# A change to a kernel

A Trainium2 kernel in Tile. Each change is traced through the code before it is run; then its result is given, and at the end why.

## The inputs

From the reference program:

~~~python
D_MODEL = 1024
BATCH = 1
SEQ = 256
DEPTH = 2
N_EVEN = (DEPTH + 1) // 2
N_ODD = DEPTH // 2
A_WIDTH = D_MODEL // 2
A_GROUP = 128
A_GROUPS = A_WIDTH // A_GROUP
A_CHUNK = 128
LN_EPS = 1e-5
B_WIDTH = D_MODEL // 2
B_HEAD = 64
B_HEADS = B_WIDTH // B_HEAD
LORA_W = 64
LORA_A = 64
LORA_G = 128
GN_EPS = 64e-5
SHIFT_W = 3 * B_WIDTH + LORA_W + LORA_A + LORA_G
EVEN_IN = 2 * A_WIDTH + SHIFT_W
C_HEAD = 64
C_HEADS = D_MODEL // C_HEAD
C_PATTERNS = ((128, 1), (512, 4), (2048, 16))
Q_BLOCK = 128
NEG_INF = -1e30
D_FF = 2816
CONV_WIDTH = 3
RMS_EPS = 1e-6
kernel_name = "hybrid_gmlp_rwkv7_dilated_attn_convffn"
_drawn_inputs = setup_inputs
def setup_inputs(seed: int = 0) -> dict:
    key = jax.random.key(seed)
    cnt = [0]
    def nk():
        cnt[0] += 1
        return jax.random.fold_in(key, cnt[0])
    def nrm(shape, scale):
        return scale * jax.random.normal(nk(), shape, jnp.float32)
    def gain(shape):
        return 1.0 + 0.02 * jax.random.normal(nk(), shape, jnp.float32)
    def unif(shape, lo, hi):
        return jax.random.uniform(nk(), shape, jnp.float32, lo, hi)
    D, E, O = D_MODEL, N_EVEN, N_ODD
    return {
        "x": nrm((BATCH, SEQ, D), 1.0),
        "ev_norm": gain((E, D)),
        "ev_w_in": nrm((E, D, EVEN_IN), D ** -0.5),
        "ev_ln_g": gain((E, A_WIDTH)),
        "ev_ln_b": nrm((E, A_WIDTH), 0.02),
        "ev_w_s": nrm((E, A_GROUPS, A_CHUNK, A_CHUNK), A_CHUNK ** -0.5),
        "ev_b_s": gain((E, A_GROUPS, A_CHUNK)),
        "ev_mu": unif((E, SHIFT_W), 0.0, 1.0),
        "ev_w0": unif((E, B_WIDTH), -6.5, -1.5),
        "ev_w2": nrm((E, LORA_W, B_WIDTH), 0.5 * LORA_W ** -0.5),
        "ev_a0": nrm((E, B_WIDTH), 0.1),
        "ev_a2": nrm((E, LORA_A, B_WIDTH), 0.5 * LORA_A ** -0.5),
        "ev_g2": nrm((E, LORA_G, B_WIDTH), LORA_G ** -0.5),
        "ev_k_k": 0.85 + nrm((E, B_WIDTH), 0.02),
        "ev_k_a": gain((E, B_WIDTH)),
        "ev_r_k": nrm((E, B_HEADS, B_HEAD), 0.1),
        "ev_gn_g": gain((E, B_WIDTH)),
        "ev_gn_b": nrm((E, B_WIDTH), 0.02),
        "ev_w_out": nrm((E, D, D), D ** -0.5),
        "od_norm": gain((O, D)),
        "od_w_qkv": nrm((O, D, 3 * D), D ** -0.5),
        "od_w_out": nrm((O, D, D), D ** -0.5),
        "ff_norm": gain((DEPTH, D)),
        "ff_w_up": nrm((DEPTH, D, 2 * D_FF), D ** -0.5),
        "ff_conv_w": nrm((DEPTH, CONV_WIDTH, 2 * D_FF), CONV_WIDTH ** -0.5),
        "ff_conv_b": nrm((DEPTH, 2 * D_FF), 0.02),
        "ff_w_down": nrm((DEPTH, D_FF, D), D_FF ** -0.5),
        "final_norm": gain((D,)),
    }
def setup_inputs(seed=0):
    import zlib
    import numpy as np
    out = dict(_drawn_inputs(seed))
    spreads = {}
    factors = {'ev_ln_g': 6.948,
     'ev_ln_b': 6.322,
     'ev_b_s': 4.773,
     'ev_w2': 8.0,
     'ev_a0': 3.987,
     'ev_k_k': 8.0,
     'ev_k_a': 8.0,
     'ev_gn_g': 8.0,
     'ev_gn_b': 8.0,
     'od_norm': 8.0,
     'ff_norm': 3.467,
     'ff_conv_b': 3.478,
     'final_norm': 2.739}
    for name, (base, spread) in spreads.items():
        noise = np.random.default_rng([zlib.crc32(name.encode()), seed]).standard_normal(out[name].shape)
        drawn = base * np.exp(spread * noise) if base else spread * noise
        out[name] = __import__('jax').numpy.asarray(drawn.astype(out[name].dtype))
    for name, factor in factors.items():
        out[name] = (out[name] * factor).astype(out[name].dtype)
    return out
~~~

## The kernel

This version passes the check below.

~~~python
import math
import numpy as np
import concourse.bass as bass
import concourse.tile as tile
from concourse import mybir
F32 = mybir.dt.float32
F32R = mybir.dt.float32r
I32 = mybir.dt.int32
AF = mybir.ActivationFunctionType
OP = mybir.AluOpType
PSUM = bass.MemoryType.PSUM
DRAM = bass.MemoryType.DRAM
D = 1024
T = 256
KT = 8
FF = 2816
FT = 22
HD = 64
NEG = -1e30
DECAY = math.exp(-0.5)
LAT = dict(lora=4500, k0=6000, k1=6000, pow0=4000, pow1=4000, ab0=1950, ab1=1950, r0=3000, r1=3000, v0=1400, v1=1400, inv0=22000, inv1=22000, lev0=2000, lev1=2000, ch0=1100, ch1=1100, sqo0=510, sqo1=510, gn0=5000, gn1=5000, ln=5000, ya=4400)
RAT = dict(lora=1.0, prod0=1.0, prod1=1.0, v0=1.0, v1=1.0, lev0=0.4, lev1=0.4, ch0=0.3, ch1=0.3)
PRI = 100
ORDER = ("k0", "r0", "k1", "r1", "v0", "v1")
PART = dict(r0=0, r1=2, k0=4, k1=6, v0=8, v1=10)
_PC = {}
_n = 0
for _k, _w in (("ev_norm", 8), ("ff_norm0", 8), ("od_norm", 8), ("ff_norm1", 8), ("final_norm", 8),
               ("mu", 14), ("w0", 4), ("a0", 4), ("k_k", 4), ("k_a", 4), ("r_k", 4), ("gn_g", 4), ("gn_b", 4), ("ln_g", 4), ("ln_b", 4)):
    _PC[_k] = _n
    _n += _w
NPC = _n
for _k, _w in (("cw00", 44), ("cw01", 44), ("cw02", 44), ("cw10", 44), ("cw11", 44), ("cw12", 44),
               ("cb0", 44), ("cb1", 44)):
    _PC[_k] = _n
    _n += _w
NPA = _n
_CC = {}
_n = 0
for _k, _w in (("ident", 128), ("ones", 1), ("nhalf", 16), ("ind", 2), ("reset", 256), ("cmask", 128), ("cent", 64), ("blk", 128),
               ("oneb", 128), ("tri", 128), ("abias", 384)):
    _CC[_k] = _n
    _n += _w
NCC = _n
NCE, NCL = _CC["reset"], _CC["oneb"]
def _consts():
    c = np.zeros((128, NCC), np.float32)
    def put(k, a):
        c[:, _CC[k]:_CC[k] + a.shape[1]] = a
    p = np.arange(128)[:, None]
    put("ident", np.eye(128, dtype=np.float32))
    put("cent", (p % 64 == np.arange(64)[None]) - 1.0 / 64)
    t = np.arange(64)[None]
    put("cmask", np.concatenate([(p % 64 < t), (p % 64 <= t)], 1))
    put("reset", np.broadcast_to((np.arange(256)[None] % 64 != 0), (128, 256)))
    q = np.arange(128)[None]
    put("blk", (p // 64 == q // 64))
    put("ind", (p // 64 == np.arange(2)[None]))
    put("ones", np.ones((128, 1)))
    put("nhalf", np.full((128, 16), -0.5))
    put("oneb", np.ones((128, 128)))
    put("tri", (p <= q))
    def mult(n):
        return ((n >= 0) & (n <= 128)).astype(int) + ((n >= 0) & (n % 4 == 0)) + ((n >= 0) & (n % 16 == 0))
    n = np.concatenate([p - q, 128 + p - np.arange(256)[None]], 1)
    m = mult(n)
    put("abias", np.where(m > 0, 8.0 * np.log(np.maximum(m, 1)), NEG))
    ci = np.zeros((128, 3 * 64), np.int32)
    s = np.arange(128)[:, None] % 64
    ci[:, 0:64] = (s // 32 == t // 32) & (s % 32 >= 16) & (t % 32 < 16)
    ci[:, 64:128] = (s // 32 == t // 32) & (s % 32 < 16) & (t % 32 >= 16)
    ci[:, 128:192] = (s < 32) & (t >= 32)
    return c, ci
def _pack(w, cols):
    k = w.shape[0] // 128
    return w[:, cols].reshape(k, 128, len(cols)).transpose(1, 0, 2)
def _piece_cols(order):
    return [np.arange(a, a + n) for a, n in order]
def layout(inp):
    f = {k: np.asarray(v) for k, v in inp.items()}
    o = {}
    o["xT"] = f["x"][0].T.reshape(KT, 128, T).transpose(1, 0, 2)
    w = f["ev_w_in"][0]
    base = 1024
    pieces = []
    for t0 in [12, 13] + [PART[x] + i for x in ORDER for i in range(2)]:
        pieces.append(_pack(w, np.arange(base + 128 * t0, base + 128 * t0 + 128)).reshape(128, -1))
    for i in range(4):
        pieces.append(_pack(w, np.arange(128 * i, 128 * i + 128)).reshape(128, -1))
    for c in range(2):
        for h in range(2):
            pieces.append(_pack(w[512 * h:512 * h + 512], np.arange(512 + 256 * c, 768 + 256 * c)).reshape(128, -1))
    o["w_in"] = np.stack(pieces)
    w = f["ev_w_out"][0]
    o["ev_wo"] = np.stack([_pack(w[512 * h:512 * h + 512], np.arange(256 * c, 256 * c + 256)).reshape(128, -1)
                           for h in range(2) for c in range(4)])
    w = f["od_w_qkv"][0]
    pieces = []
    for c in range(4):
        for h in range(2):
            pieces.append(_pack(w[512 * h:512 * h + 512], np.arange(2048 + 256 * c, 2304 + 256 * c)).reshape(128, -1))
    for j in range(8):
        for b in (0, 1024):
            pieces.append(_pack(w, np.arange(b + 128 * j, b + 128 * j + 128)).reshape(128, -1))
    o["w_qkv"] = np.stack(pieces)
    w = f["od_w_out"][0]
    o["od_wo"] = np.stack([_pack(w, np.arange(128 * c, 128 * c + 128)).reshape(128, -1) for c in range(8)])
    for l in range(2):
        w = f["ff_w_up"][l]
        o[f"w_up{l}"] = np.stack([_pack(w, np.arange(b + 128 * i, b + 128 * i + 128)).reshape(128, -1)
                                  for i in range(FT) for b in (0, FF)])
        w = f["ff_w_down"][l]
        o[f"w_dn{l}"] = np.stack([_pack(w, np.arange(128 * c, 128 * c + 128)).reshape(128, -1) for c in range(8)])
    pc = [f["ev_norm"][0], f["ff_norm"][0], f["od_norm"][0], f["ff_norm"][1], f["final_norm"], f["ev_mu"][0],
          f["ev_w0"][0], f["ev_a0"][0], f["ev_k_k"][0], f["ev_k_a"][0], f["ev_r_k"][0].reshape(-1),
          f["ev_gn_g"][0], f["ev_gn_b"][0], f["ev_ln_g"][0], f["ev_ln_b"][0]]
    pc += [f["ff_conv_w"][l, t] for l in range(2) for t in range(3)]
    pc += [f["ff_conv_b"][l] for l in range(2)]
    o["pcol"] = np.concatenate([a.reshape(-1, 128).T for a in pc], 1)
    o["lora"] = np.concatenate([np.concatenate([f["ev_w2"][0], f["ev_a2"][0]], 0), f["ev_g2"][0]], 1)
    o["wsT"] = f["ev_w_s"][0].transpose(2, 0, 1)
    o["b_s"] = f["ev_b_s"][0].reshape(1, -1)
    o["cst"], o["csti"] = _consts()
    return {k: np.ascontiguousarray(v) for k, v in o.items()}
def body(nc, tc, A, out):
    from contextlib import ExitStack
    ctx = ExitStack()
    V, S, G, PE, SP = nc.vector, nc.scalar, nc.gpsimd, nc.tensor, nc.sync
    cpool = ctx.enter_context(tc.tile_pool(name="cpool", bufs=1))
    wpool = ctx.enter_context(tc.tile_pool(name="wpool", bufs=1))
    act = ctx.enter_context(tc.tile_pool(name="act", bufs=1))
    sm = ctx.enter_context(tc.tile_pool(name="sm", bufs=2))
    ps = ctx.enter_context(tc.tile_pool(name="ps", bufs=1, space=PSUM))
    dr = ctx.enter_context(tc.tile_pool(name="dr", bufs=1, space=DRAM))
    def mm(o, l, r, start=True, stop=True):
        PE.matmul(o, l, r, start=start, stop=stop)
    def tt(o, a, b, op, eng=None):
        (eng or V).tensor_tensor(o, a, b, op)
    R = act.tile([128, KT, T], F32, name="R")
    pc = cpool.tile([128, NPA], F32, name="pc")
    warm = cpool.tile([128, 2], F32, name="warm")
    G.memset(warm, 0.0)
    S.dma_start(pc[:, :NPC], A["pcol"][:, :NPC])
    S.activation(warm[:, 0:1], warm[:, 1:2], AF.Copy)
    cst = cpool.tile([128, NCC], F32, name="cst")
    csti = cpool.tile([128, 192], I32, name="csti")
    def C(k, n):
        return cst[:, _CC[k]:_CC[k] + n]
    def P(k, i=0):
        return pc[:, _PC[k] + i:_PC[k] + i + 1]
    ident, ones = C("ident", 128), C("ones", 1)
    omu = cpool.tile([128, 14], F32, name="omu")
    V.tensor_scalar(omu, pc[:, _PC["mu"]:_PC["mu"] + 14], -1.0, 1.0, op0=OP.mult, op1=OP.add)
    oka = cpool.tile([128, 4], F32, name="oka")
    V.tensor_scalar(oka, pc[:, _PC["k_a"]:_PC["k_a"] + 4], -1.0, 1.0, op0=OP.mult, op1=OP.add)
    DN = ((0, 8), (8, 7), (15, 7))
    AHEAD = 2
    plan, made = [], []
    for i in range(18):
        plan.append((A["w_in"][i], KT, 128))
    plan += [(A["w_in"][i], 4, 256) for i in range(18, 22)]
    plan += [(A["ev_wo"][i], 4, 256) for i in range(8)]
    def plan_ffn(l):
        for i in range(2 * FT):
            plan.append((A[f"w_up{l}"][i], KT, 128))
        for d in range(KT):
            for k0, kn in DN:
                plan.append((A[f"w_dn{l}"][d][:, 128 * k0:128 * (k0 + kn)], kn, 128))
    plan_ffn(0)
    plan += [(A["w_qkv"][i], 4, 256) for i in range(8)]
    plan += [(A["w_qkv"][i], KT, 128) for i in range(8, 24)]
    plan += [(A["od_wo"][i], KT, 128) for i in range(8)]
    plan_ffn(1)
    used = [0]
    def piece():
        i = used[0]
        used[0] += 1
        while len(made) < min(len(plan), i + 1 + AHEAD):
            made.append(make_piece(*plan[len(made)]))
        w, made[i] = made[i], None
        return w
    def make_piece(src, k, n):
        sz = k * n
        raw = wpool.tile([128, 1024], F32, name="raw", tag="raw", bufs=5)
        hi = wpool.tile([128, 1024], F32R, name="whi", tag="whi", bufs=3)
        lo = wpool.tile([128, 1024], F32R, name="wlo", tag="wlo", bufs=3)
        step = sz if made else sz // 4
        for e in range(0, sz, step):
            c = slice(e, e + step)
            if not made:
                i = e // step
                SP.dma_start(R[:, 2 * i:2 * i + 2], A["xT"][:, 2 * i:2 * i + 2])
            SP.dma_start(raw[:, c], src[:, c])
            if not made:
                for j in (2 * i, 2 * i + 1):
                    norm_hilo(X, "ev_norm", j)
            S.activation(hi[:, c], raw[:, c], AF.Copy)
            tt(lo[:, c], raw[:, c], hi[:, c].bitcast(F32), OP.subtract)
        return (hi[:, :sz].rearrange("p (k n) -> p k n", k=k), lo[:, :sz].rearrange("p (k n) -> p k n", k=k))
    def split(hi, lo, src):
        S.activation(hi, src, AF.Copy)
        tt(lo, src, hi.bitcast(F32), OP.subtract)
    def mm3(o, w, wk, ncol, x, xk, start, stop):
        wh, wl = w[0][:, wk, ncol], w[1][:, wk, ncol]
        xh, xl = x[0][:, xk], x[1][:, xk]
        mm(o, wh, xh, start, False)
        mm(o, wh, xl, False, False)
        mm(o, wl, xh, False, stop)
    def norm_hilo(x, gname, k):
        S.activation(x[0][:, k], R[:, k], AF.Copy, scale=P(gname, k))
        V.scalar_tensor_tensor(x[1][:, k], R[:, k], P(gname, k), x[0][:, k].bitcast(F32), op0=OP.mult, op1=OP.subtract)
    def norm_tile(n, x, gname, k):
        S.activation(x[0][:, k], R[:, k], AF.Copy, scale=P(gname, k))
        V.scalar_tensor_tensor(x[1][:, k], R[:, k], P(gname, k), x[0][:, k].bitcast(F32), op0=OP.mult, op1=OP.subtract)
        norm_sq(n, k)
    def norm_sq(n, k):
        if k == 0:
            S.activation(n["acc"], R[:, k], AF.Square)
        else:
            sq = sm.tile([128, T], F32, name="sq", tag="sq", bufs=3)
            S.activation(sq, R[:, k], AF.Square)
            tt(n["acc"], n["acc"], sq, OP.add, G)
    def norm_new():
        return {"acc": sm.tile([128, T], F32, name="sqacc", tag="sqacc", bufs=2)}
    def rsq(dst, src, mulc, addc, op1=OP.add):
        n = dst.shape[-1] if len(dst.shape) == 2 else None
        V.tensor_scalar(dst, src, mulc, addc, op0=OP.mult, op1=op1)
        G.tensor_tensor(dst, dst, C("nhalf", 16)[:, :dst.shape[1]], OP.pow)
    def norm_stats(n):
        p1 = ps.tile([128, 512], F32, name="pst", tag="m", bufs=5)
        for b in range(2):
            mm(p1[:, b:b + 1], n["acc"][:, 128 * b:128 * b + 128], ones)
        rs = sm.tile([128, 2], F32, name="rs", tag="rs", bufs=2)
        rsq(rs, p1[:, 0:2], 1.0 / D, 1e-6)
        n["rs"] = rs
    def norm_rows(n):
        rs = n["rs"]
        p2 = ps.tile([128, 512], F32, name="prb", tag="m", bufs=5)
        for b in range(2):
            mm(p2[:, 128 * b:128 * b + 128], rs[:, b:b + 1].to_broadcast([128, 128]), ident)
        rb = sm.tile([128, T], F32, name="rb", tag="rb", bufs=2)
        V.tensor_copy(rb, p2[:, 0:T])
        n["rb"] = rb
        n["rb2"] = rb[:, None, :].to_broadcast([128, 2, T])
    def gps():
        return ps.tile([128, 2, T], F32, name="pg", tag="g", bufs=3)
    def mps():
        return ps.tile([128, 512], F32, name="pm", tag="m", bufs=5)
    def gemm_fm(o, x):
        for g in range(2):
            w = piece()
            for k in range(KT):
                mm3(o[:, g], w, k, slice(0, 128), x, k, k == 0, k == KT - 1)
                yield 327
    def gemm_tm(o, x):
        ws = [piece(), piece()]
        for b in range(2):
            sl = slice(128 * b, 128 * b + 128)
            for k in range(KT):
                wh, wl = ws[k // 4][0][:, k % 4], ws[k // 4][1][:, k % 4]
                mm(o[:, b], x[0][:, k, sl], wh, k == 0, False)
                mm(o[:, b], x[0][:, k, sl], wl, False, False)
                mm(o[:, b], x[1][:, k, sl], wh, False, k == KT - 1)
                yield 327
    def run(g):
        for _ in g:
            pass
    X = [act.tile([128, KT, T], F32R, name=f"x{i}") for i in "hl"]
    def out_tile(n, gname, d, psrc):
        tt(R[:, d], R[:, d], psrc, OP.add)
        if gname is None:
            norm_sq(n, d)
            S.activation(R[:, d], R[:, d], AF.Copy, scale=P("final_norm", d))
        else:
            norm_tile(n, X, gname, d)
    def layer_even(nxt):
        pool = tc.tile_pool(name="ev", bufs=1)
        ev = pool.__enter__()
        order = tc.manual_schedule(engines={mybir.EngineType.PE})
        order.__enter__()
        n = norm_new()
        def t2(name, dt=F32, tag="t2"):
            return ev.tile([128, 2, T], dt, name=name, tag=tag, bufs=8 if tag == "t2" else 2)
        def t4(name):
            return ev.tile([128, 1024], F32, name=name, tag="t4", bufs=5)
        def chunks(x):
            return x.rearrange("p a (c t) -> p (a c) t", c=4)
        lora = t4("lora")
        L = ev.tile([128, 2, T], F32, name="L")
        DD = ev.tile([128, 16, 65], F32, name="DD")
        gate, r_, v_ = [ev.tile([128, 4, T], F32, name=x) for x in ("gate", "r_", "v_")]
        WR = ev.tile([128, 2, 16, 192], F32, name="WR")
        BK = ev.tile([128, 16, 192], F32, name="BK")
        SV = ev.tile([128, 2, 4, 4, 64], F32, name="SV")
        blkr = ev.tile([128, 4, 128], F32, name="blkr")
        kx = [t2(f"k{h}", tag="k") for h in range(2)]
        XTs = [None, None]
        YB = [None, None]
        scrA = dr.tile([2, 16, 4160], F32, name="scrA")
        scrX = dr.tile([2, 2, 16, 4160], F32, name="scrX")
        when, pre = {}, {}
        clock = [0.0]
        def grid(m, p):
            return m[8 * p:8 * p + 8, 0:4096].rearrange("g (s t) -> s g t", t=64)
        def diag(m):
            return m.rearrange("g x -> (g x)").rearrange("(m y) -> m y", y=1040)[:, 0:1024].rearrange("m (i z) -> m i z", z=64)[:, :, 0:16]
        def mixed(o, dsts, mis):
            pr = ev.tile([128, 2, T + 1], F32, name="praw", tag="praw", bufs=2)
            G.memset(pr[:, :, 0:1], 0.0)
            tt(pr[:, :, 1:T + 1], o, n["rb2"], OP.mult)
            for g in range(2):
                t = sm.tile([128, T], F32, name="pt", tag="pt", bufs=2)
                S.activation(t, pr[:, g, 0:T], AF.Copy, scale=P("mu", mis[g]))
                V.scalar_tensor_tensor(dsts[g], pr[:, g, 1:T + 1], omu[:, mis[g]:mis[g] + 1], t, op0=OP.mult, op1=OP.add)
        def projections():
            o = gps()
            g1 = gemm_fm(o, X)
            yield next(g1)
            SP.dma_start(cst[:, :NCE], A["cst"][:, :NCE])
            for k in range(KT):
                norm_sq(n, k)
            yield from g1
            norm_stats(n)
            jobs = []
            for nm in ORDER:
                h = int(nm[1])
                dst = {"k": kx[h], "r": r_[:, 2 * h:2 * h + 2], "v": v_[:, 2 * h:2 * h + 2]}[nm[0]]
                jobs.append((nm, [dst[:, 0], dst[:, 1]], PART[nm]))
            for i, (nm, dst, mi) in enumerate(jobs):
                o2 = gps()
                g2 = gemm_fm(o2, X)
                if i == 0:
                    SP.dma_start(lora[:, 0:512], A["lora"][:, 0:512])
                    SP.dma_start(cst[:, NCE:NCL], A["cst"][:, NCE:NCL])
                    SP.dma_start(lora[:, 512:1024], A["lora"][:, 512:1024])
                    for _ in range(5):
                        yield next(g2)
                    norm_rows(n)
                    mixed(o, [L[:, 0], L[:, 1]], [12, 13])
                    when["lora"] = clock[0]
                yield from g2
                mixed(o2, dst, [mi, mi + 1])
                when[nm] = clock[0]
                if i == 2:
                    zero = t4("zero")
                    G.memset(zero, 0.0)
                    zf = scrX.rearrange("h w g x -> (h w g x)")
                    for z0 in range(0, 64 * 4160, 128 * 1024):
                        zn = min(128 * 1024, 64 * 4160 - z0)
                        S.dma_start(zf[z0:z0 + zn].rearrange("(a b) -> a b", a=128), zero[:, 0:zn // 128])
                    SP.dma_start(cst[:, NCL:], A["cst"][:, NCL:])
                    SP.dma_start(csti, A["csti"])
                    SP.dma_start(pc[:, NPC:], A["pcol"][:, NPC:])
            u = t4("u").rearrange("p (g t) -> p g t", g=4)
            vt = t4("vt").rearrange("p (b c) -> p b c", b=2)
            bw = t4("bw").rearrange("p (b g t) -> p b g t", b=2, g=4)
            bs_, wst = bw[:, 0], bw[:, 1]
            G.dma_start(bs_.rearrange("p g t -> p (g t)"),
                        bass.AP(tensor=A["b_s"].tensor, offset=A["b_s"].offset, ap=[[0, 128], [1, 512]]))
            G.dma_start(wst, A["wsT"])
            tt(wst, wst, C("tri", 128)[:, None, :].to_broadcast([128, 4, 128]), OP.mult)
            for h in range(2):
                o = gps()
                yield from gemm_fm(o, X)
                tt(u[:, 2 * h:2 * h + 2], o, n["rb2"], OP.mult)
            pp = mps()
            mm(pp, C("oneb", 128), wst.rearrange("p g t -> p (g t)"))
            for g in range(4):
                V.scalar_tensor_tensor(bs_[:, g], pp[:, 128 * g:128 * g + 128], P("ln_b", g), bs_[:, g], op0=OP.mult, op1=OP.add)
            yield 865
            for c in range(2):
                o = gps()
                yield from gemm_tm(o, X)
                for b in range(2):
                    S.activation(vt[:, b, 256 * c:256 * c + 256], o[:, b], AF.Copy, scale=n["rs"][:, b:b + 1])
            st = sm.tile([128, 2, 6], F32, name="st", tag="st", bufs=1)
            mv = sm.tile([128, 2, 2], F32, name="mv", tag="mv", bufs=1)
            rl = sm.tile([128, 2], F32, name="rl", tag="rl", bufs=1)
            for b in range(2):
                V.bn_stats(st[:, b], vt[:, b])
                V.bn_aggr(mv[:, b], st[:, b])
            rsq(rl, mv[:, :, 1], 1.0, 1e-5)
            for b in range(2):
                V.tensor_scalar(vt[:, b], vt[:, b], mv[:, b, 0:1], rl[:, b:b + 1], op0=OP.subtract, op1=OP.mult)
            yield ("lat", LAT["ln"])
            for b in range(2):
                pp = mps()
                for g in range(4):
                    mm(pp[:, 128 * g:128 * g + 128], vt[:, b, 128 * g:128 * g + 128], wst[:, g])
                bs = slice(128 * b, 128 * b + 128)
                mx = sm.tile([128, 4, 128], F32, name="mxd", tag="b2", bufs=1)
                for g in range(4):
                    V.scalar_tensor_tensor(mx[:, g], pp[:, 128 * g:128 * g + 128], P("ln_g", g), bs_[:, g], op0=OP.mult, op1=OP.add)
                tt(u[:, :, bs], mx, u[:, :, bs], OP.mult)
                split(X[0][:, 0:4, bs], X[1][:, 0:4, bs], u[:, :, bs])
                yield 872
            yield ("lat", LAT["ya"])
            for c in range(4):
                w = piece()
                o = gps()
                for g in range(2):
                    for k in range(4):
                        mm3(o[:, g], w, k, slice(128 * g, 128 * g + 128), X, k, k == 0, k == 3)
                        yield 327
                tt(R[:, 2 * c:2 * c + 2], R[:, 2 * c:2 * c + 2], o, OP.add)
        cm = C("cmask", 128)
        AX = mybir.AxisListType.X
        def stream(h):
            js = (2 * h, 2 * h + 1)
            jsl = slice(2 * h, 2 * h + 2)
            g8 = slice(8 * h, 8 * h + 8)
            k_ = kx[h]
            if h == 0:
                yield ("need", "lora", LAT["lora"])
                S.activation(L[0:64, 0], L[0:64, 0], AF.Tanh)
                S.activation(L[:, 1], L[:, 1], AF.Sigmoid)
                for i in range(2):
                    pre[i] = t2("sig"), t2("a")
                for j in range(4):
                    cs = slice(128 * j, 128 * j + 128)
                    sig, a = pre[j // 2]
                    pw = mps()
                    mm(pw[:, 0:T], lora[0:64, cs], L[0:64, 0])
                    S.activation(sig[:, j % 2], pw[:, 0:T], AF.Sigmoid, bias=P("w0", j))
                    mm(pw[:, T:2 * T], lora[64:128, cs], L[64:128, 0])
                    S.activation(a[:, j % 2], pw[:, T:2 * T], AF.Sigmoid, bias=P("a0", j))
                    yield ("pe", 870, 0, RAT["lora"])
                G.memset(DD[:, :, 0:1], 1.0)
                when["pre"] = clock[0]
            yield ("need", "pre", 0)
            sig, a = pre[h]
            cum, DI = t2("cum"), t2("DI")
            for i in range(2):
                V.tensor_tensor_scan(cum[:, i], C("reset", 256), sig[:, i], 0.0, op0=OP.mult, op1=OP.add)
            S.activation(DD[:, g8, 1:65], chunks(cum), AF.Exp, scale=-DECAY)
            S.activation(DI, cum, AF.Exp, scale=DECAY)
            yield ("need", f"k{h}", LAT[f"k{h}"])
            sqk, rne, kd, ad = t2("sqk"), t2("rne"), t2("kd"), t2("ad")
            rn = sm.tile([128, 8], F32, name="rn", tag="rn", bufs=2)
            for i, j in enumerate(js):
                S.activation(sqk[:, i], k_[:, i], AF.Square, scale=P("k_k", j))
            pk = mps()
            pkv = pk[:, 0:8].rearrange("p (b h) -> p b h", b=2)
            for i in range(2):
                for b in range(2):
                    mm(pkv[:, b, 2 * i:2 * i + 2], sqk[:, i, 128 * b:128 * b + 128], C("ind", 2))
            V.tensor_scalar(rn, pk[:, 0:8], 1e-24, None, op0=OP.max)
            G.tensor_tensor(rn, rn, C("nhalf", 16)[:, 0:8], OP.pow)
            rnef = rne.rearrange("p a t -> p (a t)")
            S.copy(rnef.rearrange("p (a t) -> p a t", t=64), rn[:, :, None].to_broadcast([128, 8, 64]))
            for i, j in enumerate(js):
                V.scalar_tensor_tensor(chunks(kd[:, i:i + 1]), chunks(k_[:, i:i + 1]), P("k_k", j), DD[:, 4 * j:4 * j + 4, 0:64], op0=OP.mult, op1=OP.mult)
            tt(ad, a, DI, OP.mult)
            for i, j in enumerate(js):
                V.scalar_tensor_tensor(ad[:, i], ad[:, i], P("k_k", j), k_[:, i], op0=OP.mult, op1=OP.mult)
                S.activation(a[:, i], a[:, i], AF.Identity, scale=P("k_a", j), bias=oka[:, j:j + 1])
            tt(k_, k_, a, OP.mult)
            tt(BK[:, g8, 64:128], chunks(k_), chunks(DI), OP.mult)
            for p in range(2):
                q = slice(64 * p, 64 * p + 64)
                tt(WR[q, p, g8, 128:192], ident[q, 64 * p:64 * p + 64][:, None, :].to_broadcast([64, 8, 64]),
                   DD[q, g8, 64:65].to_broadcast([64, 8, 64]), OP.mult)
            yield ("pe", 860, LAT[f"pow{h}"], 0)
            pb_ = mps()
            for i in range(2):
                for b in range(2):
                    e0 = 256 * b + 128 * i
                    mm(pb_[:, T * i + 128 * b:T * i + 128 * b + 128], rnef[:, e0:e0 + 128], ident)
            pbc = pb_.rearrange("p (a t) -> p a t", t=64)
            for p in range(2):
                q = slice(64 * p, 64 * p + 64)
                tt(WR[q, p, g8, 0:64], chunks(kd[q]), pbc[q], OP.mult)
            for p in range(2):
                q = slice(64 * p, 64 * p + 64)
                V.scalar_tensor_tensor(BK[q, g8, 128 * p:128 * p + 64], chunks(ad[q]), -1.0, pbc[q], op0=OP.mult, op1=OP.mult)
            yield ("pe", 872, LAT[f"ab{h}"], 0)
            yield ("need", f"r{h}", LAT[f"r{h}"])
            for p in range(2):
                q = slice(64 * p, 64 * p + 64)
                tt(WR[q, p, g8, 64:128], chunks(r_[q, jsl]), DD[q, g8, 1:65], OP.mult)
            for p in range(2):
                q, o_ = slice(64 * p, 64 * p + 64), slice(64 - 64 * p, 128 - 64 * p)
                for g in range(4 * h, 4 * h + 4):
                    pp = mps()
                    g2 = slice(2 * g, 2 * g + 2)
                    for i in range(2):
                        mm(pp[:, 192 * i:192 * i + 192], BK[q, 2 * g + i, 64 * p:64 * p + 128], WR[q, p, 2 * g + i, :])
                    pv = pp[:, 0:384].rearrange("p (i n) -> p i n", i=2)
                    tt(BK[q, g2, 0:128], pv[q, :, 0:128], cm[q][:, None, :].to_broadcast([64, 2, 128]), OP.mult)
                    tt(WR[o_, p, g2, 0:128], pv[o_, :, 0:128], cm[o_][:, None, :].to_broadcast([64, 2, 128]), OP.mult)
                    S.activation(BK[q, g2, 128:192], pv[q, :, 128:192], AF.Copy)
                    S.activation(WR[o_, p, g2, 128:192], pv[o_, :, 128:192], AF.Copy)
                    yield ("pe", 646, 0, RAT[f"prod{h}"])
                S.dma_start(grid(scrA[h], p), BK[q, g8, 0:64])
            yield ("mark",)
            at = ev.tile([64, 16, 16], F32, name="at", tag="at", bufs=1)
            S.dma_start(at, diag(scrA[h]))
            xx = ev.tile([64, 2, 16, 16], F32, name="xx", tag="xx", bufs=1)
            tmp = ev.tile([64, 512], F32, name="ftmp", tag="ftmp", bufs=1)
            G.memset(xx[:, 0], 0.0)
            xf = xx[:, 0].rearrange("p i j -> p (i j)")
            G.memset(xf[:, 0:256:17], 1.0)
            x_ = xx[:, 0]
            def blocks8(ap, lo, sizes):
                return bass.AP(tensor=ap.tensor, offset=ap.offset + lo, ap=[list(ap.ap[0]), [136, 2]] + sizes)
            for i in range(1, 8):
                tv = tmp[:, 0:2 * i * i].rearrange("p (b j m) -> p b j m", b=2, j=i)
                tt(tv, blocks8(x_, 0, [[1, i], [16, i]]), blocks8(at, i, [[0, i], [16, i]]), OP.mult)
                V.tensor_reduce(blocks8(x_, 16 * i, [[1, i]]), tv, axis=AX, op=OP.add)
            tv = tmp.rearrange("p (k j l) -> p k j l", k=8, j=8)
            z8 = ev.tile([64, 8, 8], F32, name="z8", tag="z8", bufs=1)
            tt(tv, at[:, 0:8, 8:16].rearrange("p l k -> p k l")[:, :, None, :].to_broadcast([64, 8, 8, 8]),
               x_[:, 0:8, 0:8].rearrange("p l j -> p j l")[:, None, :, :].to_broadcast([64, 8, 8, 8]), OP.mult)
            V.tensor_reduce(z8, tv, axis=AX, op=OP.add)
            tt(tv, x_[:, 8:16, 8:16][:, :, None, :].to_broadcast([64, 8, 8, 8]),
               z8.rearrange("p k j -> p j k")[:, None, :, :].to_broadcast([64, 8, 8, 8]), OP.mult)
            V.tensor_reduce(x_[:, 8:16, 0:8], tv, axis=AX, op=OP.add)
            XT = t4(f"XT{h}").rearrange("p (w g t) -> p w g t", w=2, g=8)
            S.dma_start(diag(scrX[h, 0]), xx[:, 0])
            V.tensor_copy(xx[:, 1], xx[:, 0].rearrange("p i j -> p j i"))
            S.dma_start(diag(scrX[h, 1]), xx[:, 1])
            for w in range(2):
                for p in range(2):
                    S.dma_start(XT[64 * p:64 * p + 64, w], grid(scrX[h, w], p))
            yield ("need", f"v{h}", LAT[f"v{h}"])
            for p in range(2):
                G.memset(SV[64 * p:64 * p + 64, p, jsl, 0, :], 0.0)
            pp = mps()
            for g in range(8):
                j, c = 2 * h + g // 4, g % 4
                for p in range(2):
                    q, o_ = slice(64 * p, 64 * p + 64), slice(64 - 64 * p, 128 - 64 * p)
                    mm(pp[o_, 64 * g:64 * g + 64], v_[q, j, 64 * c:64 * c + 64], C("cent", 64)[q])
                if g % 4 == 3:
                    yield ("pe", 648, 0, RAT[f"v{h}"])
            pv = pp.rearrange("p (j c n) -> p j c n", j=2, c=4)
            for p in range(2):
                o_ = slice(64 - 64 * p, 128 - 64 * p)
                S.copy(SV[o_, p, jsl], pv[o_])
            pg = mps()
            for i, j in enumerate(js):
                mm(pg[:, T * i:T * i + T], lora[:, 512 + 128 * j:640 + 128 * j], L[:, 1])
            S.copy(gate[:, jsl], pg.rearrange("p (a b) -> p a b", a=2))
            yield ("pe", 870, 0, RAT[f"v{h}"])
            for j in js:
                V.tensor_scalar(blkr[:, j], C("blk", 128), P("r_k", j), None, op0=OP.mult)
            tt(r_[:, jsl], r_[:, jsl], k_, OP.mult)
            pp = mps()
            for i, j in enumerate(js):
                mm(pp[:, T * i:T * i + T], blkr[:, j], r_[:, j])
            tt(v_[:, jsl], v_[:, jsl], pp.rearrange("p (a b) -> p a b", a=2), OP.mult)
            for j in js:
                S.activation(v_[:, j], v_[:, j], AF.Identity, bias=P("gn_b", j))
            tt(v_[:, jsl], v_[:, jsl], gate[:, jsl], OP.mult)
            for j in js:
                S.activation(gate[:, j], gate[:, j], AF.Copy, scale=P("gn_g", j))
            yield ("pe", 870, 0, RAT[f"v{h}"])
            yield ("after", "prod", LAT[f"inv{h}"])
            XI, TI = XT[:, 0], XT[:, 1]
            YI = chunks(t2("YI"))
            def each(l, r):
                pp = mps()
                for g in range(8):
                    for p in range(2):
                        q = slice(64 * p, 64 * p + 64)
                        mm(pp[q, 64 * g:64 * g + 64], l[q, g], r[q, g])
                return pp.rearrange("p (g t) -> p g t", g=8)
            def mk(i):
                return csti[:, 64 * i:64 * i + 64][:, None, :].to_broadcast([128, 8, 64])
            At = BK[:, g8, 0:64]
            S.copy(YI, each(At, XI))
            yield ("pe", 1300, LAT[f"lev{h}"], RAT[f"lev{h}"])
            px = each(TI, YI)
            yield ("pe", 1300, 0, RAT[f"lev{h}"])
            pt = each(YI, TI)
            V.copy_predicated(XI, mk(0), px)
            V.copy_predicated(TI, mk(1), pt)
            yield ("pe", 1300, LAT[f"lev{h}"], RAT[f"lev{h}"])
            S.copy(YI, each(At, XI))
            yield ("pe", 1300, LAT[f"lev{h}"], RAT[f"lev{h}"])
            V.copy_predicated(TI, mk(2), each(YI, TI))
            yield ("pe", 1300, LAT[f"lev{h}"], RAT[f"lev{h}"])
            oT = t2("oT")
            YB[h] = [t2(f"yb{i}", F32R) for i in "hl"]
            def heads():
                for j in js:
                    for p in range(2):
                        yield j, p, slice(64 * p, 64 * p + 64), slice(64 * (j - 2 * h), 64 * (j - 2 * h) + 64)
            for c in range(4):
                pw = mps()
                for j, p, q, e in heads():
                    mm(pw[q, e], WR[:, p, 4 * j + c, 0:64], SV[:, p, j, c])
                w0 = sm.tile([128, 128], F32, name="w0t", tag="w0t", bufs=3)
                V.tensor_copy(w0, pw[:, 0:128])
                yield ("pe", 330, LAT[f"ch{h}"], RAT[f"ch{h}"])
                pq = mps()
                for j, p, q, e in heads():
                    mm(pq[q, e], TI[q, 4 * (j - 2 * h) + c], w0[q, e])
                qs = sm.tile([128, 128], F32, name="qst", tag="qst", bufs=3)
                V.tensor_copy(qs, pq[:, 0:128])
                yield ("pe", 330, LAT[f"ch{h}"], RAT[f"ch{h}"])
                if c < 3:
                    pn = mps()
                    for j, p, q, e in heads():
                        mm(pn[q, e], WR[:, p, 4 * j + c, 128:192], SV[:, p, j, c], True, False)
                        mm(pn[q, e], BK[q, 4 * j + c, 128:192], qs[q, e], False, True)
                    for p in range(2):
                        q = slice(64 * p, 64 * p + 64)
                        (S.copy if p else V.tensor_copy)(SV[q, p, jsl, c + 1, :], pn[q, 0:128].rearrange("p (j n) -> p j n", j=2))
                    yield ("pe", 660, 0, RAT[f"ch{h}"])
                po = mps()
                for j, p, q, e in heads():
                    mm(po[q, e], SV[:, p, j, c], WR[:, p, 4 * j + c, 64:128], True, False)
                    mm(po[q, e], qs[q, e], BK[q, 4 * j + c, 64:128], False, True)
                S.copy(oT[:, :, 64 * c:64 * c + 64], po[:, 0:128].rearrange("p (j n) -> p j n", j=2))
                yield ("pe", 660, max(0, LAT[f"ch{h}"] - 660) if c < 3 else 0, RAT[f"ch{h}"])
                if c % 2:
                    yield ("side", epilogue(h, c // 2, oT))
        def epilogue(h, b, oT):
            jsl = slice(2 * h, 2 * h + 2)
            bs = slice(128 * b, 128 * b + 128)
            o_ = oT[:, :, bs]
            sqo = sm.tile([128, 2, 128], F32, name="sqo", tag="sqo", bufs=2)
            S.activation(sqo, o_, AF.Square)
            yield ("pe", 0, LAT[f"sqo{h}"], 0)
            pk = mps()
            for i in range(2):
                mm(pk[:, 2 * i:2 * i + 2], sqo[:, i], C("ind", 2))
            r2 = sm.tile([128, 4], F32, name="r2", tag="r2", bufs=2)
            rsq(r2, pk[:, 0:4], 1.0 / HD, 64e-5)
            r2e = sm.tile([128, 4, 64], F32, name="r2e", tag="r2e", bufs=1)
            S.copy(r2e, r2[:, :, None].to_broadcast([128, 4, 64]))
            yield ("pe", 430, LAT[f"gn{h}"], 0)
            pv = mps()
            for i in range(2):
                mm(pv[:, 128 * i:128 * i + 128], r2e[:, 2 * i:2 * i + 2].rearrange("p a b -> p (a b)"), ident)
            tt(o_, o_, pv[:, 0:256].rearrange("p (j n) -> p j n", j=2), OP.mult)
            tt(o_, o_, gate[:, jsl, bs], OP.mult)
            tt(o_, o_, v_[:, jsl, bs], OP.add)
            split(YB[h][0][:, :, bs], YB[h][1][:, :, bs], o_)
            yield ("pe", 440, 0, 0)
        def drive():
            proj = projections()
            free = [0.0]
            live = True
            owed = 0.0
            def advance():
                while True:
                    if clock[0] < free[0]:
                        return False
                    c = next(proj, None)
                    if c is None:
                        return None
                    if isinstance(c, tuple):
                        free[0] = clock[0] + c[1]
                        continue
                    clock[0] += c
                    return c
            jobs = [{"g": stream(h), "at": 0.0, "need": None, "prod": 0.0} for h in range(2)]
            while jobs or live:
                for jb in jobs:
                    if jb["need"] is not None:
                        nm, lat = jb["need"]
                        if nm not in when:
                            continue
                        jb["at"], jb["need"] = max(jb["at"], when[nm] + lat), None
                ready = [jb for jb in jobs if jb["need"] is None and jb["at"] <= clock[0]]
                if owed > 0 and live:
                    c = advance()
                    if c is None:
                        live = False
                    if c:
                        owed -= c
                        continue
                    owed = 0.0
                if not ready:
                    c = advance() if live else None
                    if c is None:
                        live = False
                    if not c:
                        later = [jb["at"] for jb in jobs if jb["need"] is None] + ([free[0]] if live else [])
                        if not later:
                            break
                        clock[0] = max(clock[0], min(later)) + 1e-3
                    continue
                jb = ready[0]
                with tc.high_priority(offset=PRI):
                    y = next(jb["g"], None)
                if y is None:
                    jobs.remove(jb)
                elif y[0] == "need":
                    jb["need"] = y[1:]
                elif y[0] == "after":
                    jb["at"] = max(jb["at"], jb["prod"] + y[2])
                elif y[0] == "mark":
                    jb["prod"] = clock[0]
                elif y[0] == "side":
                    jobs.insert(0, {"g": y[1], "at": clock[0], "need": None, "prod": 0.0})
                else:
                    clock[0] += y[1]
                    jb["at"] = clock[0] + y[2]
                    owed += y[1] * y[3]
        drive()
        for c in range(4):
            w = piece()
            o = gps()
            for g in range(2):
                for k in range(4):
                    mm3(o[:, g], w, k, slice(128 * g, 128 * g + 128), YB[k // 2], k % 2, k == 0, k == 3)
            for g in range(2):
                out_tile(nxt, "ff_norm0", 2 * c + g, o[:, g])
        order.__exit__(None, None, None)
        pool.__exit__(None, None, None)
    def ffn(l, n, nxt, gname):
        pool = tc.tile_pool(name=f"ff{l}", bufs=1)
        fp = pool.__enter__()
        H = [fp.tile([128, FT, T], F32R, name=f"h{x}{l}") for x in "hl"]
        for i in range(FT):
            o = gps()
            run(gemm_fm(o, X))
            if i == 0:
                norm_stats(n)
                norm_rows(n)
            z = fp.tile([128, 2, T + 2], F32, name="z", tag="z", bufs=3)
            G.memset(z[:, :, 0:2], 0.0)
            tt(z[:, :, 2:T + 2], o, n["rb2"], OP.mult)
            y = fp.tile([128, 2, T], F32, name="y", tag="y", bufs=3)
            for g in range(2):
                ch = i + FT * g
                S.activation(y[:, g], z[:, g, 2:T + 2], AF.Identity, scale=P(f"cw{l}2", ch), bias=P(f"cb{l}", ch))
                V.scalar_tensor_tensor(y[:, g], z[:, g, 1:T + 1], P(f"cw{l}1", ch), y[:, g], op0=OP.mult, op1=OP.add)
                V.scalar_tensor_tensor(y[:, g], z[:, g, 0:T], P(f"cw{l}0", ch), y[:, g], op0=OP.mult, op1=OP.add)
            S.activation(y[:, 0], y[:, 0], AF.Silu)
            tt(y[:, 0], y[:, 0], y[:, 1], OP.mult, G)
            split(H[0][:, i], H[1][:, i], y[:, 0])
        for d in range(KT):
            o = gps()
            for k0, kn in DN:
                w = piece()
                for k in range(kn):
                    mm3(o[:, 0], w, k, slice(0, 128), H, k0 + k, k0 + k == 0, k0 + k == FT - 1)
            out_tile(nxt, gname, d, o[:, 0])
        pool.__exit__(None, None, None)
    def layer_odd(n, nxt):
        pool = tc.tile_pool(name="od", bufs=1)
        od = pool.__enter__()
        vt = od.tile([128, 2, 1024], F32, name="vtok")
        Yt = [od.tile([128, KT, T], F32R, name=f"ya{i}") for i in "hl"]
        ab = C("abias", 384)
        blocks = ((0, 128), (128, 384))
        qks, sTs = {}, {}
        def values(c):
            o = gps()
            run(gemm_tm(o, X))
            if c == 0:
                norm_stats(n)
                norm_rows(n)
            for b in range(2):
                S.activation(vt[:, b, 256 * c:256 * c + 256], o[:, b], AF.Copy, scale=n["rs"][:, b:b + 1])
        def project(j):
            o = gps()
            run(gemm_fm(o, X))
            qk = od.tile([128, 2, T], F32, name="qk", tag="qk", bufs=3)
            tt(qk, o, n["rb2"], OP.mult)
            qks[j] = qk
        def scores(j):
            qk = qks.pop(j)
            for p in range(2):
                q = slice(64 * p, 64 * p + 64)
                pc_ = mps()
                mm(pc_[:, 0:128], qk[q, 0, 0:128], qk[q, 1, 0:128])
                mm(pc_[:, 128:384], qk[q, 0, 128:256], qk[q, 1, 0:256])
                sc = od.tile([128, 384], F32, name="sc", tag="sc", bufs=4)
                mx = sm.tile([128, 2], F32, name="mx", tag="mx", bufs=4)
                sums = sm.tile([128, 2], F32, name="sums", tag="sums", bufs=4)
                for b, (lo, hi) in enumerate(blocks):
                    V.tensor_tensor_reduce(sc[:, lo:hi], pc_[:, lo:hi], ab[:, lo:hi], 1.0, -3e38, OP.add, OP.max, mx[:, b:b + 1])
                V.tensor_scalar(mx, mx, -0.125, None, op0=OP.mult)
                for b, (lo, hi) in enumerate(blocks):
                    S.activation(sc[:, lo:hi], sc[:, lo:hi], AF.Exp, scale=0.125, bias=mx[:, b:b + 1], accum_out=sums[:, b:b + 1])
                V.reciprocal(sums, sums)
                for b, (lo, hi) in enumerate(blocks):
                    V.tensor_scalar(sc[:, lo:hi], sc[:, lo:hi], sums[:, b:b + 1], None, op0=OP.mult)
                sTs[j, p] = sc
        def weighted(j):
            py = mps()
            for p in range(2):
                q = slice(64 * p, 64 * p + 64)
                sc = sTs.pop((j, p))
                pt = mps()
                for i in range(3):
                    PE.transpose(pt[:, 128 * i:128 * i + 128], sc[:, 128 * i:128 * i + 128], ident)
                sT = od.tile([128, 384], F32, name="sT", tag="sT", bufs=3)
                S.copy(sT, pt[:, 0:384])
                hs = slice(128 * j + 64 * p, 128 * j + 64 * p + 64)
                mm(py[q, 0:256], vt[:, 0, hs], sT[:, 0:256], True, False)
                mm(py[q, 128:256], vt[:, 1, hs], sT[:, 256:384], False, True)
            split(Yt[0][:, j], Yt[1][:, j], py[:, 0:T])
        for c in range(4):
            values(c)
        for j in range(10):
            if j < 8:
                project(j)
            if 0 <= j - 1 < 8:
                scores(j - 1)
            if j >= 2:
                weighted(j - 2)
        ws, os = {}, {}
        for d0 in range(0, KT, 2):
            for d in (d0, d0 + 1):
                ws[d], os[d] = piece(), gps()
                for k in range(7):
                    mm3(os[d][:, 0], ws[d], k, slice(0, 128), Yt, k, k == 0, False)
            for d in (d0, d0 + 1):
                mm3(os[d][:, 0], ws[d], 7, slice(0, 128), Yt, 7, False, True)
                out_tile(nxt, "ff_norm1", d, os[d][:, 0])
        pool.__exit__(None, None, None)
    n1 = norm_new()
    layer_even(n1)
    n2 = norm_new()
    ffn(0, n1, n2, "od_norm")
    n3 = norm_new()
    layer_odd(n2, n3)
    n4 = norm_new()
    ffn(1, n3, n4, None)
    norm_stats(n4)
    norm_rows(n4)
    for h in range(4):
        hs = slice(2 * h, 2 * h + 2)
        tt(R[:, hs], R[:, hs], n4["rb2"], OP.mult)
        SP.dma_start(out[:, hs], R[:, hs])
    ctx.close()
def kernel(**inputs):
    import concourse.bacc as bacc
    from concourse.bass_utils import run_bass_kernel_spmd
    arrays = layout(inputs)
    nc = bacc.Bacc("TRN2", target_bir_lowering=False, num_devices=1)
    A = {n: nc.dram_tensor(n, a.shape, mybir.dt.from_np(a.dtype), kind="ExternalInput").ap() for n, a in arrays.items()}
    out = nc.dram_tensor("outT", (128, KT, T), F32, kind="ExternalOutput").ap()
    with tile.TileContext(nc) as tc:
        body(nc, tc, A, out)
    r = run_bass_kernel_spmd(nc, [arrays], core_ids=[0])
    o = r.results[0]["outT"]
    return np.ascontiguousarray(o.transpose(2, 1, 0).reshape(1, T, D))
~~~

## The check

Each version is built for the chip and then run in the instruction-level simulator with its race detector on. The run must end, and the outputs must be finite and agree with the reference within bounds. A version can fail by a data race, a semaphore race, a deadlock, NaN or inf, wrong values, a read of memory that it has not written, or a refusal by the build. The simulator fills memory that was never written with NaN and refuses most reads of bytes that still belong to an earlier tile. Tile gives a tile its slot at its first write; tiles of one tag take their slots in the order in which the code first writes them, while other ready work may be reordered; a deadlock over slots is found when the kernel is built.

## Change 1, to the kernel above

~~~diff
--- before.py
+++ after.py
@@ -18,7 +18,7 @@
 HD = 64
 NEG = -1e30
 DECAY = math.exp(-0.5)
-LAT = dict(lora=4500, k0=6000, k1=6000, pow0=4000, pow1=4000, ab0=1950, ab1=1950, r0=3000, r1=3000, v0=1400, v1=1400, inv0=22000, inv1=22000, lev0=2000, lev1=2000, ch0=1100, ch1=1100, sqo0=510, sqo1=510, gn0=5000, gn1=5000, ln=5000, ya=4400)
+LAT = dict(sqk0=1500, sqk1=1500, lora=4500, k0=6000, k1=6000, pow0=4000, pow1=4000, ab0=1950, ab1=1950, r0=3000, r1=3000, v0=1400, v1=1400, inv0=22000, inv1=22000, lev0=2000, lev1=2000, ch0=1100, ch1=1100, sqo0=510, sqo1=510, gn0=5000, gn1=5000, ln=5000, ya=4400)
 RAT = dict(lora=1.0, prod0=1.0, prod1=1.0, v0=1.0, v1=1.0, lev0=0.4, lev1=0.4, ch0=0.3, ch1=0.3)
 PRI = 100
 ORDER = ("k0", "r0", "k1", "r1", "v0", "v1")
@@ -421,24 +421,26 @@
                     sig, a = pre[j // 2]
                     pw = mps()
                     mm(pw[:, 0:T], lora[0:64, cs], L[0:64, 0])
+                    mm(pw[:, T:2 * T], lora[64:128, cs], L[64:128, 0])
                     S.activation(sig[:, j % 2], pw[:, 0:T], AF.Sigmoid, bias=P("w0", j))
-                    mm(pw[:, T:2 * T], lora[64:128, cs], L[64:128, 0])
                     S.activation(a[:, j % 2], pw[:, T:2 * T], AF.Sigmoid, bias=P("a0", j))
                     yield ("pe", 870, 0, RAT["lora"])
                 G.memset(DD[:, :, 0:1], 1.0)
                 when["pre"] = clock[0]
             yield ("need", "pre", 0)
+            yield ("need", f"k{h}", LAT[f"k{h}"])
+            sqk = t2("sqk")
+            for i, j in enumerate(js):
+                S.activation(sqk[:, i], k_[:, i], AF.Square, scale=P("k_k", j))
             sig, a = pre[h]
             cum, DI = t2("cum"), t2("DI")
             for i in range(2):
                 V.tensor_tensor_scan(cum[:, i], C("reset", 256), sig[:, i], 0.0, op0=OP.mult, op1=OP.add)
             S.activation(DD[:, g8, 1:65], chunks(cum), AF.Exp, scale=-DECAY)
             S.activation(DI, cum, AF.Exp, scale=DECAY)
-            yield ("need", f"k{h}", LAT[f"k{h}"])
-            sqk, rne, kd, ad = t2("sqk"), t2("rne"), t2("kd"), t2("ad")
+            yield ("pe", 0, LAT[f"sqk{h}"], 0)
+            rne, kd, ad = t2("rne"), t2("kd"), t2("ad")
             rn = sm.tile([128, 8], F32, name="rn", tag="rn", bufs=2)
-            for i, j in enumerate(js):
-                S.activation(sqk[:, i], k_[:, i], AF.Square, scale=P("k_k", j))
             pk = mps()
             pkv = pk[:, 0:8].rearrange("p (b h) -> p b h", b=2)
             for i in range(2):
~~~

### Trace

1. The diff, hunk by hunk.
- Hunk 1 adds `sqk0=1500, sqk1=1500` to `LAT`.
- Hunk 2a moves `mm(pw[:, T:2 * T], lora[64:128, cs], L[64:128, 0])` ahead of the first Sigmoid. It touches `pw` (PSUM tag "m", bufs=5), `lora` and `L`.
- Hunk 2b moves the `need k{h}` yield, `t2("sqk")` and the two Squares ahead of `cum` and `DI`. It touches tag "t2" (bufs=8) and `kx[h]`.
- Hunk 2c adds `yield ("pe", 0, LAT[f"sqk{h}"], 0)` and removes the old Squares.

2. The new yield. `sqk0` and `sqk1` are defined by hunk 1. The four-element tuple reaches the `else` branch of `drive`: the clock gains 0, `jb["at"] = clock[0] + 1500`, and `owed` gains 0*0. That check closes.

3. The size of `pw`. `mps()` gives `[128, 512]` F32, which is 2048 bytes per partition, one bank. With T=256, columns 0:256 and 256:512 lie in the same bank. Both stationary operands have 128 columns (`cs`), so both outputs cover partitions 0-127, all four quadrants.

4. The row tiles. The first matmul reads `lora[0:64, cs]` and `L[0:64, 0]`; the second reads `lora[64:128, cs]` and `L[64:128, 0]`. The Trainium skill, "TensorE: Matmul & The Clock Gate", states that the row position follows the operands' start partition, and that matmuls in distinct row groups run concurrently, starting a few nanoseconds apart. These two sit on rows 0-63 and rows 64-127.

5. What ordered them before? For j=0 the old order was mm A, then `S.activation(sig[:, 0], pw[:, 0:T], ...)`, then mm B. Tile serializes two different engines on one bank of a tensor. The Sigmoid waited for A to complete, and B waited for the Sigmoid. That chain was the only completion wait between A and B.

6. What orders them after? For j=0 the order is mm A, mm B, Sigmoid into `sig[:, 0]`, Sigmoid into `a[:, 0]`. A waits for its slot and for the Tanh on `L[0:64, 0]`. B waits for `L[64:128, 0]` from `mixed` and for `lora[:, 0:512]`, and it writes columns disjoint from A's. No instruction of another engine stands between them, and Tile gives two TensorE instructions queue order only. Does program order suffice? Matmuls start and end in order, but their writes overlap in time across row groups. The Trainium skill, "PSUM — Partial Sum Buffer", states that different row tiles may not access one bank at the same time and that software must synchronize them. It also records a collision error from four fp32 columns upward; each matmul here writes 256. Trips j=1, 2 (`pre[1]`, columns 256:384 of `lora`) and 3 (384:512) each take one `mps()` tile and repeat the pair. The result is an unordered pair of PSUM writes on one bank and the same quadrants.

7. The written-bits. Both matmuls carry `start=True, stop=True`. B's start clears the bits over the bank, not the data, and nothing accumulates onto A's columns afterwards. The Sigmoid still reads A's values, so this adds no separate fault.

8. The moved Squares. They read `k_ = kx[h]`, written by `mixed(o2, dst, ...)` before `when[nm] = clock[0]`; the `need k{h}` yield moved ahead of them. `tt(k_, k_, a, OP.mult)` still comes later, so the unmodified k is squared. `sqk[:, 0]` and `sqk[:, 1]` are both written before the `pkv` matmuls read them.

9. Tag "t2", eight slots. Stream 0 writes sig0, a0, sig1, a1 (4), sqk0 (5), cum0 (6), DI0 (7), then rne0 (8). cum0 is released after the two Exps and sig0 after the scans, so kd0 and ad0 take those slots; sqk0 is released after the `pk` matmuls. Stream 1 now waits for k1, third in `ORDER`, before taking `cum` and `DI`, where it formerly took them right after "pre". Two 16-step projections (16 × 327 = 5232 each) separate k0 from k1, against stream 0's 1500+860+4000 to its last reads of rne0, kd0 and ad0. At stream 1's start sig1, a1 and at most a0, DI0, rne0, kd0, ad0 are live, which is 7, and a0 and DI0 have their last reads already issued. sqk1, cum1 and DI1 therefore find slots. The exact interleaving depends on the driver clock, but this count shows no cycle.

10. Weighing. The slot count and the moved reads close. The removed Sigmoid between the two row-tile matmuls leaves a bank conflict present in the instruction stream on every schedule, first at j=0 of stream 0, before any later change runs. A slot deadlock at build is only a remote possibility. The forecast is a data race on the bank of `pw`.

Verdict before the run: it fails with a data race (chance of passing: 10 in 100).

### Result

The version failed with a data race.

~~~text
PsumBankConflict: PSUM bank conflict (core 0): PE WRITE(pm_347) and the earlier PE WRITE(pm_347) both use PSUM bank 4, partitions 0-31, and nothing orders them: the earlier instruction is PE instruction #110 and engine PE is only synchronized with PE instructions through #75. PSUM collision: two Tensor Engine matmuls from different row tiles (stationary operands at SBUF partitions 0 and 64, tiling mode 64x128) write the same PSUM bank quadrant (partitions 0-127 and 0-127) without ordering. The PE array runs different row tiles of one tiling mode concurrently; on trn2 this is NRT error 1004 (PSUM_COLLISION) at 4 or more fp32 columns per matmul and silently wrong sums at 1-2 columns.
Prior Instruction I-348 :  PE Matmult wait:S[Activation_49]>=29 out=[dt.float32@pm_347_set:[[512, 128], [1, 256]]] in=[dt.float32@L_94_set:[[512, 64], [1, 256]], dt.float32@lora_93_set:[[1024, 64], [1, 128]]] start_tensor_calc=True stop_tensor_calc=True tile_size=(64, 128) tile_position=(0, 0) 
Current Instruction I-349 :  PE Matmult out=[dt.float32@pm_347_set+256:[[512, 128], [1, 256]]] in=[dt.float32@L_94_set+32768:[[512, 64], [1, 256]], dt.float32@lora_93_set+65536:[[1024, 64], [1, 128]]] start_tensor_calc=True stop_tensor_calc=True tile_size=(64, 128) tile_position=(64, 0)  update:S[PE_49]+=11
~~~

## Trying a fix

Step 6 found it: I-348 is the `L[0:64, 0]` matmul, tile position (0, 0), and I-349 the `L[64:128, 0]` matmul, position (64, 0). Both write `pm_347` in bank 4. Separate PSUM tiles remove the shared bank while keeping both matmuls ahead of the Sigmoid.

~~~diff
--- before.py
+++ after.py
@@ -422,7 +422,8 @@
                     pw = mps()
                     mm(pw[:, 0:T], lora[0:64, cs], L[0:64, 0])
-                    mm(pw[:, T:2 * T], lora[64:128, cs], L[64:128, 0])
+                    pa = mps()
+                    mm(pa[:, 0:T], lora[64:128, cs], L[64:128, 0])
                     S.activation(sig[:, j % 2], pw[:, 0:T], AF.Sigmoid, bias=P("w0", j))
-                    S.activation(a[:, j % 2], pw[:, T:2 * T], AF.Sigmoid, bias=P("a0", j))
+                    S.activation(a[:, j % 2], pa[:, 0:T], AF.Sigmoid, bias=P("a0", j))
                     yield ("pe", 870, 0, RAT["lora"])
                 G.memset(DD[:, :, 0:1], 1.0)
~~~

Live tiles `pw` and `pa` hold different banks, and reuse of either waits for its Sigmoid. The four trips now take eight tiles of tag "m" instead of four, two at a time against five slots; each Sigmoid needs only its own matmul, so no cycle arises. PSUM stays at 5 + 3 = 8 banks. The remaining risk is the reordered "t2" writes, whose eight slots appear to suffice. Chance of passing: 89 in 100.

The patched version passed the check.

The run confirms that one PSUM tile per row tile clears the conflict, and that the moved Squares, the new yield and the "t2" order pass along with it; the patched version was not run on a chip. The patch cures the fault and keeps both matmuls ahead of the first Sigmoid. It gives up four more tiles of tag "m" over the four trips. The added `LAT` entries were not tested alone.

## Why change 1 failed

The rule comes from the Trainium skill, "PSUM — Partial Sum Buffer": different row tiles may not write one bank at once, and software must synchronize them. In the original kernel the first Sigmoid lay between the two matmuls: it waited for the first, and the second waited for it on the shared bank.

A chip would be harmed too (not run): the same page records error 1004 from four fp32 columns upward, and these matmuls write 256.

The trace in hindsight. The forecast was right, and by the real cause. Step 6 decided it, resting on steps 3 to 5.

The operand offsets in the message, 65536 = 64 × 1024 and 32768 = 64 × 512, confirm step 10's "first at j=0". Step 9 estimated the driver's interleaving instead of tracing it. The first result settles that doubt: the version was built and reached the simulator, so there was no slot deadlock on "t2". The trace named no second fault, and the patched version, which keeps the moved Squares and the new yield of steps 2 and 8, showed none.

To carry over. When a change leaves two matmuls on one PSUM tile with no wait for the first one's completion between them, for example by moving an instruction of another engine out from between them, compare the start partitions of their operands. If the tiling mode is the same, the row tiles differ, and the outputs share a bank and quadrant, queue order does not separate the writes, even on disjoint columns.
